# A change to a kernel

A Trainium2 kernel in raw Bass. Each change is traced through the code before it is run; then its result is given, and at the end why.

## The inputs

From the reference program:

~~~python
D_MODEL = 1024
BATCH = 1
SEQ = 512
DEPTH = 2
D_NSA = 512
D_LRU = 512
D_CONV = 512
D_MIX = D_NSA + D_LRU + D_CONV
HEAD_DIM = 64
N_HEADS = D_NSA // HEAD_DIM
N_KV = 2
N_REP = N_HEADS // N_KV
KV_W = N_KV * HEAD_DIM
L_CMP = 32
S_CMP = 16
CMP_HIDDEN = 256
L_SLC = 64
K_SEL = 16
WINDOW = 512
Q_BLOCK = 128
N_BRANCH = 3
ROPE_THETA = 10000.0
LRU_BLOCKS = 8
LRU_BLOCK_W = D_LRU // LRU_BLOCKS
LRU_CONV = 4
LRU_C = 8.0
CONV_K = 31
EPS = 1e-6
NEG = -1e30
FORCE = 1e4
COL_SIZES = (D_NSA, KV_W, KV_W, KV_W, KV_W, KV_W, KV_W, N_HEADS * N_BRANCH,
             D_NSA, D_LRU, D_LRU, D_CONV, D_CONV, D_CONV)
N_IN = D_NSA * 2 + KV_W * 6 + N_HEADS * N_BRANCH + D_LRU * 2 + D_CONV * 3
GRID_W = 64
MEM_LEN = 256
NEG_2 = -1e30
A_HEADS = 8
A_KV_HEADS = 2
B_HEADS = 8
B_KV_HEADS = 2
B_WINDOW = 128
C_HEADS = 8
C_Q_RANK = 256
C_KV_RANK = 128
C_NOPE = 64
C_ROPE = 32
C_V = 64
D_HEADS = 8
D_WIN_R = 8
D_WIN_C = 16
X_HEADS = 4
X_HEAD_DIM = 128
IN_AB = sum(AB_SIZES)
def setup_inputs(seed=0):
    out = dict(first_inputs(seed))
    for name, value in second_inputs(seed + 1).items():
        if name != "x":
            out[name + "_2"] = value
    return out
def setup_inputs(seed=0):
    import zlib
    import numpy as np
    out = dict(_drawn_inputs(seed))
    spreads = {}
    factors = {'norm_g': 3.485,
     'b_gate': 8.0,
     'cmp_pos': 8.0,
     'lru_b_a': 8.0,
     'lru_b_i': 8.0,
     'conv_dw_b': 3.587,
     'conv_ln_g': 6.511,
     'conv_ln_b': 7.163,
     'g_mix_2': 3.475,
     'g_qa_2': 8.0,
     'g_ka_2': 8.0,
     'sink_b_2': 64.0,
     'g_cq_2': 8.0,
     'g_ckv_2': 8.0,
     'rpb_d_2': 6.407,
     'g_xq_2': 7.287,
     'g_mem_2': 4.42}
    for name, (base, spread) in spreads.items():
        noise = np.random.default_rng([zlib.crc32(name.encode()), seed]).standard_normal(out[name].shape)
        drawn = base * np.exp(spread * noise) if base else spread * noise
        out[name] = __import__('jax').numpy.asarray(drawn.astype(out[name].dtype))
    for name, factor in factors.items():
        out[name] = (out[name] * factor).astype(out[name].dtype)
    return out
~~~

## The kernel

This version passes the check below. Parts that the changes do not touch are left out, as marked.

~~~python
from contextlib import ExitStack
import numpy as np
import concourse.bass as bass
from concourse import mybir
F32 = mybir.dt.float32
F32R = mybir.dt.float32r
I32 = mybir.dt.int32
ALU = mybir.AluOpType
ACT = mybir.ActivationFunctionType
AX = mybir.AxisListType
P = 128
T = 512
NT = T // P
D = 1024
DC = D // P
LAYERS = 2
HD = 64
N_CMP = 31
CMP_PAD = 32
L_CMP = 32
S_CMP = 16
CONV_K = 31
LRU_K = 4
FF = 2816
FC = FF // P
FH = FC // 2
MEM = 256
EPS = 1e-6
NEG = -1e30
GRID = 64
CUT = 4
SLOT = CUT * P
RAW_RING = 7
SPLIT_RING = 4
PAIRS = {"NSA": 2, "AB2": 2, "D2": 2, "C2": 2, "X2": 1}
TURN_LAG = {1: 2, 2: 1}
VALUE_LAG = {1: 3, 2: 2}
LN_TILES = 44
NEXT_SPLIT = 10
LOW_LAG = 2
E_RING = 8
PT_RING = 4
SCORES = (1, 2, 3, 0)
GATE_CHUNKS = (2, 2, 4)
WARM_END = {"NSA": 0, "AB2": 4, "D2": 1, "C2": 1, "X2": 2}
WARM_TURN = {"NSA": {}, "AB2": {0: 2}, "D2": {0: 2}, "C2": {0: 2}, "X2": {0: 2}}
SUMS = 32
TAPS = {"A": [0, 0, 0, 6, 5] + 3 * [1, 2, 6, 8, 4],
        "B": [1, 0, 4, 3, 0, 5, 0, 0, 0, 2, 0, 6, 2, 6, 0, 3, 3, 5, 6, 4, 0]}
COLS = dict(zip(
    ("q", "k_c", "v_c", "k_s", "v_s", "k_w", "v_w", "g", "z_nsa", "u_lru", "z_lru", "glu_a", "glu_b", "z_conv"),
    np.cumsum([0, 512, 128, 128, 128, 128, 128, 128, 24, 512, 512, 512, 512, 512]).tolist()))
LATENT_ORDER = (("uq", 0), ("uq", 1), ("qc", 0), ("kc", 0), ("vc", 0), ("qc", 1), ("qc", 2), ("kc", 1), ("vc", 1), ("qc", 3), ("kc", 2),
                ("vc", 2), ("kc", 3), ("vc", 3))
HEAD_KINDS = ("q", "z_nsa", "qn", "qr")
class Strip:
    def __init__(self, part, kind, idx, weight, layer, col, chunks, operand, width=P, cols=T, twice=False, stat=None):
        self.part, self.kind, self.idx, self.weight, self.layer = part, kind, idx, weight, layer
        self.col, self.width, self.chunks, self.operand, self.cols = col, width, chunks, operand, cols
        self.twice, self.stat = twice, stat
        self.whole = kind in ("cmp1", "cmp2")
        self.columns = np.arange(col, col + width)
        if kind in HEAD_KINDS:
            first = col - P * idx + HD * idx
            self.columns = np.concatenate([np.arange(first, first + HD), np.arange(first + 4 * HD, first + 5 * HD)])
class Piece:
    def __init__(self, at, k, m, w, strip):
        self.at, self.k, self.m, self.w, self.strip = at, k, m, w, strip
        self.whole = strip.whole
        self.pool = not self.whole and not (strip.part[0] in ("XK", "XV") and k)
def plan():
    strips = []
    def add(*a, **k):
        strips.append(Strip(*a, **k))
    for l in range(LAYERS):
        for c in range(4):
            for kind in ("z_lru", "u_lru", "glu_b", "glu_a", "z_conv"):
                add(("A", l), kind, c, "w_in", l, COLS[kind] + P * c, DC, ("h1", l))
        b = [("k_c", 0), ("v_c", 0), ("q", 0), ("q", 1), ("c", 0, 0), ("q", 2), ("c", 0, 1), ("q", 3), ("d", 0), ("k_s", 0),
             ("c", 1, 0), ("v_s", 0), ("c", 1, 1), ("k_w", 0), ("d", 1), ("v_w", 0), ("g", 0),
             ("z_nsa", 0), ("z_nsa", 1), ("z_nsa", 2), ("z_nsa", 3)]
        for kind, *i in b:
            if kind == "c":
                add(("B", l), "cmp1", tuple(i), "cmp_w1", (l, i[0]), P * i[1], 16, ("cmp", l, i[0]), cols=2 * N_CMP)
            elif kind == "d":
                add(("B", l), "cmp2", i[0], "cmp_w2", (l, i[0]), 0, 2, ("hid", l, i[0]), width=HD, cols=2 * N_CMP, twice=True)
            else:
                add(("B", l), kind, i[0], "w_in", l, COLS[kind] + P * i[0], DC, ("h1", l))
        for c in range(4):
            add(("PW", l), "pw2", c, "conv_w_pw2", l, P * c, 4, ("un", l))
        for c in range(DC):
            add(("OUT", l), "resid", c, "w_out", l, P * c, 12, ("mix", l), stat=("h1", l + 1) if l + 1 < LAYERS else ("h2", 0))
    for l in range(LAYERS):
        if l == 0:
            add(("AB", 0), "kr", 0, "w_in_ab_2", 0, 768 + 512, DC, ("h2", l))
            add(("AB", 0), "kn", 0, "w_in_ab_2", 0, 512, DC, ("h2", l))
            for m, kind in ((0, "qn"), (1, "qr")):
                for c in range(4):
                    add(("AB", 0), kind, c, "w_in_ab_2", 0, 768 * m + P * c, DC, ("h2", l))
                add(("AB", 0), "v", m, "w_in_ab_2", 0, 768 * m + 640, DC, ("h2", l))
            for c in range(DC):
                add(("OUT2", l), "resid", c, "w_out_ab_2", 0, P * c, DC, ("mix2", l), stat=("h3", l))
        else:
            for c in range(2):
                add(("DN", 0), "cq", c, "w_in_cd_2", 0, P * c, DC, ("h2", l))
            add(("DN", 0), "ckv", 0, "w_in_cd_2", 0, 256, DC, ("h2", l))
            add(("DN", 0), "krope", 0, "w_in_cd_2", 0, 384, DC, ("h2", l))
            strips[-1].columns = 384 + np.tile(np.arange(32), 4)
            for kind, col in (("qd", 416), ("kd", 928), ("vd", 1440)):
                for c in range(4):
                    add(("DN", 0), kind, c, "w_in_cd_2", 0, col + P * c, DC, ("h2", l))
            for kind, i in LATENT_ORDER:
                query = kind in ("uq", "qc")
                add(("C", 0), kind, i, "w_uq_2" if query else "w_ukv_2", 0, 0, 2 if query else 1, ("cq",) if query else ("ckv",))
                first, wide, heads = {"uq": (HD, 96, 4), "qc": (0, 96, 2), "kc": (0, P, 2), "vc": (HD, P, 2)}[kind]
                strips[-1].columns = np.concatenate([wide * h + first + np.arange(P // heads) for h in range(heads * i, heads * i + heads)])
            for c in range(DC):
                add(("OUT2", l), "resid", c, "w_out_cd_2", 0, P * c, DC, ("mix2", l), stat=("h3", l))
        for c in range(4):
            add(("XK", l), "xk", c, "w_xkv_2", l, P * c, DC, ("mem", l), cols=MEM)
# ... lines 121 to 172 left out
def build(nc, stream, x_in, mem_in, pos_in, par_in, const_in, extra_in, lruw_in, bias_in, out, counts):
    STRIPS, PIECES, _ = plan()
    new = {}
    first_pass = counts is None
    with ExitStack() as ctx:
# ... lines 178 to 191 left out
        def after(topic, key=None):
# ... lines 193 to 232 left out
        def strip_bank(n):
            return bank[2 if n == 2 else 7 if n in LAST_GATE.values() else n % 2]
# ... lines 235 to 431 left out
        for part, name in FACTOR.items():
# ... lines 433 to 435 left out
            elif part[0] == "XQ":
                FACTOR_STRIP[name] = (rng[0] - 1, 0), (rng[0], 6), rng[0]
            elif part == ("A", 0):
                FACTOR_STRIP[name] = (rng[2], 0), (rng[2], 5), rng[0]
            else:
                FACTOR_STRIP[name] = (rng[0], 7), (rng[1], 4), rng[0]
        SOURCE = {}
        for s in STRIPS:
            if s.stat is not None:
                SOURCE.setdefault(s.stat, {})[s.idx] = s.n
        def op_free(name, c):
            kind, l = name
            if name in (("h1", 1), ("h2", 0)):
                i = 0 if kind == "h1" else 1
                return STRIPS[part_range(STRIPS, ("OUT", i))[-1]].pieces[0] if c < 4 else last_of(part_range(STRIPS, ("PW", i))[-1])
            if name == ("h2", 1):
                return last_of(part_range(STRIPS, ("FF", 0, 1))[-1])
            if kind == "h3":
                return STRIPS[part_range(STRIPS, ("OUT2", l))[-1]].pieces[c // 4]
            if kind == "h4":
                return last_of(part_range(STRIPS, ("XQ" if c < 4 else "XO", l))[-1])
            return None
        EARLY = {}
        for name, cs in ((("h1", 1), (4, 5, 6)), (("h2", 0), (4, 5, 6)), (("h2", 1), range(7)), (("h4", 0), range(4)), (("h4", 1), range(4))):
            for c in cs:
                EARLY[SOURCE[name][c]] = name, c
        for l in range(LAYERS):
            for part in ("XK", "XV"):
                for n in part_range(STRIPS, (part, l)):
                    EARLY[n] = ("h3", l), STRIPS[n].idx + (0 if part == "XK" else 4)
        GAINS = {"h1": "norm_g", "h2": "g_mix", "h3": "g_xq", "h4": "g_ffn"}
        def left_over(name):
            return [c for c in range(DC - 1) if (name, c) not in EARLY.values()]
        DEFER = {PROGRAM[i][1] for i in range(len(PROGRAM) - 1) if PROGRAM[i][0] == "strips" and PROGRAM[i + 1][0] == "norm"
                 and PROGRAM[i][1][0] in ("OUT", "XO", "DOWN")}
        BEFORE_ATTENTION = {PROGRAM[i][1] for i in range(len(PROGRAM) - 1) if PROGRAM[i][0] == "strips" and PROGRAM[i + 1][0] == "end"
                            and PROGRAM[i][1][0] != "PW"}
        FOLLOWS = {}
        for i, step in enumerate(PROGRAM):
            if step[0] == "attend":
                FOLLOWS[step[1]] = next(part_range(STRIPS, st[1])[0] for st in PROGRAM[i:] if st[0] == "strips")
        DRAIN = {"NSA": ((), (0, 0), (), (0, 0, 1, 1, 1, 1)),
                 "AB2": ((0, 0), (0, 0, 0, 0, 1), (), (1, 1, 1, 1, 1, 0, 1)),
                 "C2": ((0, 0), (0, 0, 0, 0, 1), (), (1, 1, 1, 1, 1, 0, 1)),
                 "D2": ((0,), (0, 1), (), (1,)),
                 "X2": ((), (), (), (0, 0, 1, 1))}
        TURNS = [s.n for s in STRIPS if s.kind in ("v_s", "v_w", "v", "vd", "vc", "xv")]
        for i, n in enumerate(TURNS):
            STRIPS[n].turn = i
        ATT, Y_GROUP, at_tile, at_group = {}, {}, 0, 0
        held, turned = {}, {}
        for step in PROGRAM:
            if step[0] == "attend":
                ts = tiles(step[1])
                family = {"NSA": ("mix", step[1][1]), "X2": ("mix3", step[1][1]), "AB2": ("mix2", 0)}.get(step[1][0], ("mix2", 1))
                for t in ts:
                    t["a"], t["g"] = at_tile, at_group
                    n = at_tile - ts[0]["a"]
                    t["bank"] = SCORES[n % len(SCORES)]
                    t["held"] = held.get(t["bank"])
                    held[t["bank"]] = at_tile
                    t["first"], t["last"] = t["pos"] == 0, t["pos"] == t["size"] - 1
                    t["out"], t["out_held"] = (6, at_group - 1) if step[1][0] == "NSA" else (6 + at_group % 2, at_group - 2)
                    t["turn"] = 4 + n % 2
                    if PAIRS[step[1][0]] == 2:
                        third = t["out"] if step[1][0] != "NSA" else 7 if n >= LN_TILES else 4
                        t["turn"] = (4, 5, third, 4 if third != 4 else 5)[n % 4]
                    t["turn_held"] = turned.get(t["turn"])
                    turned[t["turn"]] = at_tile
                    at_tile += 1
                    at_group += t["last"]
                    for c in t["chunks"]:
                        Y_GROUP[family, c] = t["g"]
                ATT[step[1]] = ts
        def groups_of(part):
            n = 2 * PAIRS[part[0]]
            return [[ATT[part][i + j:i + j + 2] for j in range(0, n, 2)] for i in range(0, len(ATT[part]), n)]
        def lags_of(part):
            return TURN_LAG[PAIRS[part[0]]], VALUE_LAG[PAIRS[part[0]]]
        def moments_of(part, s):
            n = 2 * PAIRS[part[0]]
            return range(n * s, n * s + n)
        def steps_of(part):
            return len(groups_of(part)) + VALUE_LAG[PAIRS[part[0]]] + 2 - PAIRS[part[0]]
        def in_group(groups, s):
            return groups[s] if 0 <= s < len(groups) else []
        ENDS = 0
        for i, step in enumerate(PROGRAM):
            if step[0] == "end":
                PROGRAM[i] = ("end", ENDS)
                ENDS += 1
        def split_topic(p):
            return "weights_split_pool" if PIECES[p].pool else "weights_split"
        SLOT_OF, BEFORE_IN_SLOT, used = {}, {}, [None] * SPLIT_RING
        for p, q in enumerate(PIECES):
            if not q.whole:
                SLOT_OF[p] = len(SLOT_OF) % SPLIT_RING
                BEFORE_IN_SLOT[p] = used[SLOT_OF[p]]
                used[SLOT_OF[p]] = p
        def last_of(n):
            return STRIPS[min(n, len(STRIPS) - 1)].pieces[-1]
        def XV(h):
            return temp[:, (6 * T + MEM * h):(6 * T + MEM * h + MEM)]
        def mixed(name, k):
            return ybuf[:, mixed_chunk(name, k), :]
        def mixed_chunk(name, k):
            if name[0] == "mix":
                return (4, 0, 8)[k // 4] + k % 4
            return (k + 4) % 8 if name == ("mix2", 1) else k
        def extras(part):
            ex = {}
            def at(i, *stage):
                ex.setdefault(i, []).append(stage)
            kind = part[0]
            if kind == "NSA":
                l = part[1]
                at(8, "ln_sum", l)
                at(10, "ln_mean", l)
                at(12, "ln_spread", l)
                for c in range(4):
                    at(14 + c, "ln_centre", l, c)
                    at(37 + c, "ln_scale", l, c)
                    at(72 + c // 2, "ln_silu", l, c)
                    at(74 + c // 2, "ln_split", l, c)
                    at(48 + c, "split", ("mix", l), c)
                at(6, "gate_taken", l)
                at(72, "gate_silu", l)
                at(30, "ln_var", l)
                at(32, "ln_factor", l)
                at(35, "ln_spread_factor", l)
                for j in range(3):
                    at(18 * (j + 1) + 9, "split", ("mix", l), 4 + j)
            elif kind == "AB2":
                for k in range(7):
                    at(8 * (k + 1) + 8, "split", ("mix2", 0), k)
            elif kind == "D2":
                for g in range(2):
                    at(8 * g + 10, "bias_load", g)
                    for h in range(2):
                        at(8 * g + 14 + h, "bias_scale", g, 2 * g + h)
            elif kind == "C2":
                for k in range(6):
                    at(18 + k, "split", ("mix2", 1), k)
                at(32, "split", ("mix2", 1), 6)
            elif kind == "X2":
                for k in range(2):
                    at(16 + k, "split", ("mix3", part[1]), k)
            return ex
        LN_MEAN, LN_V, LN_R, LN_T = small[:, 76:80], small[:, 64:68], small[:, 68:72], small[:, 72:76]
        def sums_of(name):
            m, f = name[0] == "mem", name[0] == "first"
            a = 64 + 12 * (m or f)
            n = (MEM if m else T) // P
            if f:
                buf, total = [u_conv[:, 0, PAD:], u_conv[:, 1, PAD:]], u_conv[:, 2, PAD:]
            else:
                buf, total = (mem_sq, mem_sq_sum) if m else (sq, sq_sum)
            return (buf, total, n, 4 * (m or f),
                    small[:, a:a + n], small[:, a + 4:a + 4 + n], small[:, a + 8:a + 8 + n])
        def turn_src(s):
            if s.kind == "v_s" or s.kind == "v" and s.idx == 0:
                return vraw[0], (0, 1)
            if s.kind == "v":
                return tmp(9), (2, 3)
            if s.kind == "v_w":
                return vraw[1], (2, 3)
            if s.kind == "vd":
# ... lines 603 to 709 left out
        def _(pe):
# ... lines 711 to 739 left out
            def strip(n, fresh, between, held=None):
# ... lines 741 to 743 left out
                if n > 2:
                    pe.wait_ge(*taken(n - 1 if n in LAST_GATE.values() else n - 2))
# ... lines 746 to 851 left out
            def attend(part):
                ts, between = ATT[part], extras(part)
                steps = DRAIN[part[0]]
                def scores(pair):
                    for t in pair:
                        if t["held"] is not None:
                            pe.wait_ge(*after("maxed", t["held"]))
                    if part[0] == "C2" and pair is first:
                        pe.wait_ge(*after("rope_keys", 0))
                    if pair[0]["cmp"]:
                        for b in range(NT):
                            for x, y in ((0, 0), (0, 1), (1, 0)):
                                for t in pair:
                                    dst = score_bank(t)[:, CMP_PAD * b:CMP_PAD * b + CMP_PAD]
                                    ins = pe.matmul(dst, t["q"][b][x], t["k"][y], start=(x + y == 0), stop=(x == 1))
                                    if x == 1 and b == NT - 1:
                                        ins.then_inc(*mark("scores", t["a"]))
                        return
                    if part[0] == "C2":
                        for x, y in ((0, 0), (0, 1), (1, 0)):
                            for t in pair:
                                pe.matmul(score_bank(t), t["q"][x], t["k"][y], start=(x + y == 0), stop=False)
                        for x, y in ((0, 0), (0, 1), (1, 0)):
                            for t in pair:
                                ins = pe.matmul(score_bank(t), t["more"][0][x], t["more"][1][y], start=False, stop=(x == 1))
                                if x == 1:
                                    ins.then_inc(*mark("scores", t["a"]))
                        return
                    for x, y in ((0, 0), (0, 1), (1, 0)):
                        for t in pair:
                            ins = pe.matmul(score_bank(t), t["q"][x], t["k"][y], start=(x + y == 0), stop=(x == 1))
                            if x == 1:
                                ins.then_inc(*mark("scores", t["a"]))
                def turn(t):
                    a = t["a"]
                    if t["turn_held"] is not None:
                        pe.wait_ge(*after("probs_copied", t["turn_held"]))
                    if t["turn"] == t["out"] and t["out_held"] >= 0:
                        pe.wait_ge(*after("outputs_taken", t["out_held"]))
                    if t["turn"] == 7 and part[0] == "NSA":
                        pe.wait_ge(*after("ln_scaled", (part[1], 3)))
                    warm(t["turn"], WARM_TURN[part[0]].get(a - ts[0]["a"], 0))
                    pe.wait_ge(*after("probs", a))
                    for b in range(1 if t["cmp"] else len(t["pv"])):
                        ins = pe.transpose(bank[t["turn"]][:, P * b:P * b + P], E[a % E_RING][:, P * b:P * b + P], ident)
                    ins.then_inc(*mark("probs_turned", a))
                def value(t, b):
                    a, r = t["a"], t["r"]
                    out = bank[t["out"]]
                    last = b == len(t["pv"]) - 1
                    if t["cmp"]:
                        v, qs = t["pv"][b]
                        ins = pe.matmul(out[HD * r:HD * r + HD, qs], v, PT[a % PT_RING][:, 0:P], start=(b == 0), stop=False)
                    else:
                        dst = out[HD * r:HD * r + HD, t["qs"]] if t["width"] == HD else out[:, P * r:P * r + P]
                        ins = pe.matmul(dst, t["pv"][b], PT[a % PT_RING][:, P * b:P * b + P], start=t["start"] and b == 0, stop=t["stop"] and last)
                    if last:
                        ins.then_inc(*mark("values", a))
                def values(pair):
                    for t in pair:
                        pe.wait_ge(*after("probs_copied", t["a"]))
                        if t["first"] and t["out_held"] >= 0:
                            pe.wait_ge(*after("outputs_taken", t["out_held"]))
                        if t["first"] and t["size"] == 4:
                            pe.wait_ge(*after("probs_copied", t["a"] + 2))
                    blocks = range(len(pair[0]["pv"]))
                    if pair[0]["width"] == HD:
                        for b in blocks:
                            for t in pair:
                                value(t, b)
                    else:
                        for t in pair:
                            for b in blocks:
                                value(t, b)
                groups = groups_of(part)
                first = groups[0][0]
                turn_lag, value_lag = lags_of(part)
                for s in range(steps_of(part)):
                    for pair in in_group(groups, s):
                        scores(pair)
                    if part[0] == "NSA" and s + 1 < len(GATE_CHUNKS):
                        for _ in range(GATE_CHUNKS[s + 1]):
# ... lines 934 to 948 stand in the diff
                drain(part, steps[3])
            def extra_stage(kind, l, c=None):
                if kind in ("ln_sum", "ln_var"):
                    if kind == "ln_sum":
                        pe.wait_ge(*taken(LAST_GATE[l]))
                    pe.wait_ge(*after("ln_added" if kind == "ln_sum" else "ln_squares", l))
                    for i in range(NT):
                        ins = pe.matmul(bank[7][:, i:i + 1], u_conv[:, 0, PAD + P * i:PAD + P * i + P], C("ones")[:, 0:1], start=True, stop=True)
                    ins.then_inc(*mark(kind, l))
                elif kind in ("ln_spread", "ln_spread_factor"):
                    pe.wait_ge(*after("ln_mean" if kind == "ln_spread" else "ln_factor", l))
                    f = LN_MEAN if kind == "ln_spread" else LN_R
                    for i in range(NT):
                        ins = pe.matmul(bank[7][:, P * i:P * i + P], f[:, i:i + 1].to_broadcast([P, P]), ident, start=True, stop=True)
                    ins.then_inc(*mark(kind, l))
            def rope_src(s):
                return RAW(s.n)
            def pe_end(k, part):
                pe.drain().then_inc(*mark("part_ended_pe", ("P", k)))
                warm(7, WARM_END[part[0]])
                if part[0] == "NSA":
                    gate = LAST_GATE[part[1]]
                    begun[gate] = strip(gate, False, {})
                    for _ in range(GATE_CHUNKS[0]):
                        next(begun[gate])
                pe.wait_ge(*after("part_ended_act", ("A", k)))
                pe.wait_ge(*after("part_ended", ("D", k)))
            seen = set()
            pe.wait_ge(*after("par_in", 0))
            for _ in range(3):
                pe.matmul(bank[7][:, :], par[:, 0:P], par[:, 0:T], start=True, stop=True)
            for at, step in enumerate(PROGRAM):
                kind = step[0]
                if kind == "strips":
                    rng = run_of(step[1])
                    for n in rng:
                        between = {}
                        for name, ((n1, k1), (n2, k2), _) in FACTOR_STRIP.items():
                            if n == n1:
                                between[k1] = lambda name=name: factor_sum(name)
                            if n == n2:
                                between[k2] = lambda name=name: factor_spread(name)
                        if step[1] == ("AB", 0) and n == rng[2]:
                            between[0] = first_spread
                        if step[1] == ("AB", 0) and n == rng[1]:
                            warm(4, 1)
                        for _ in begun.pop(n, None) or strip(n, STRIPS[n].operand not in seen, between):
                            pass
                        seen.add(STRIPS[n].operand)
                        stages(n, rng, side, late)
                    flush(rng, side, late)
                elif kind == "attend":
                    attend(step[1])
                elif kind == "end":
                    pe_end(step[1], next(later[1] for later in PROGRAM[at:] if later[0] == "attend"))
                elif kind == "final":
                    factor_sum(("final", 0))
                    factor_spread(("final", 0))
        @block.scalar
        def _(act):
            state = {"split": 0}
            def split_to(p_end):
                while state["split"] <= min(p_end, len(PIECES) - 1):
                    p = state["split"]
                    state["split"] += 1
                    if PIECES[p].whole:
                        continue
                    m, w, j = PIECES[p].m, PIECES[p].w, SLOT_OF[p]
                    act.wait_ge(*after(f"weights_in{p % RAW_RING}", p))
                    if BEFORE_IN_SLOT[p] is not None:
                        act.wait_ge(*after("weights_used", BEFORE_IN_SLOT[p]))
                    act.activation(w_hi[:, j, 0:m * w], w_raw[:, p % RAW_RING, 0:m * w], ACT.Copy
                                   ).then_inc(*mark("weights_high", p))
            def high(name, k, src, scale=1.0):
                act.activation(operand(name, k)[0], src, ACT.Copy, scale=scale).then_inc(*mark("operand_high", (name, k)))
            def square(name, c, src):
                buf, total, nt, _, _, _, _ = sums_of(name)
                if c >= 3:
                    act.wait_ge(*after("squares_added", (name, c - 2)))
                act.activation(total if c == 0 else buf[c % 2], src, ACT.Square).then_inc(*mark("squares", (name, c)))
# ... lines 1029 to 1173 left out
            def attend(part):
# ... lines 1175 to 1190 left out
                def copy(t):
# ... lines 1192 to 1195 left out
                    if a >= PT_RING:
                        act.wait_ge(*after("values", a - PT_RING))
                    n = P * (1 if t["cmp"] else len(t["pv"]))
                    act.activation(PT[a % PT_RING][:, 0:n], bank[t["turn"]][:, 0:n], ACT.Copy).then_inc(*mark("probs_copied", a))
                groups = groups_of(part)
                turn_lag, _ = lags_of(part)
                for s in range(steps_of(part)):
                    if NEXT_SPLIT in moments_of(part, s):
                        split_to(last_of(FOLLOWS[part] + 1))
                    to_exp = [t for pair in in_group(groups, s) for t in pair]
                    to_copy = [t for pair in in_group(groups, s - turn_lag) for t in pair]
                    if PAIRS[part[0]] == 1:
# ... lines 1208 to 1321 left out
        def _(dve):
# ... lines 1323 to 1635 left out
            def attend(part):
# ... lines 1637 to 1689 left out
                def output(t):
                    g, w = t["g"], t["width"]
                    dve.wait_ge(*after("values", t["a"]))
# ... lines 1693 to 1700 left out
                groups = groups_of(part)
                _, value_lag = lags_of(part)
                for s in range(steps_of(part)):
                    if NEXT_SPLIT in moments_of(part, s):
                        split_to(last_of(FOLLOWS[part] + 1))
                    now, before = in_group(groups, s), in_group(groups, s - 1)
                    if PAIRS[part[0]] == 1:
                        for t in [t for pair in now for t in pair][:1]:
                            maxed(t)
                        for t in [pair[1] for pair in in_group(groups, s - value_lag - 1)]:
# ... lines 1711 to 1716 left out
                    else:
# ... lines 1718 to 1723 left out
                        for t in [pair[1] for pair in in_group(groups, s - value_lag)]:
# ... lines 1725 to 2049 left out
~~~

## The check

Each version is built for the chip and then run in the instruction-level simulator with its race detector on. The run must end, and the outputs must be finite and agree with the reference within bounds. A version can fail by a data race, a semaphore race, a deadlock, NaN or inf, wrong values, a read of memory that it has not written, or a refusal by the build. The simulator fills memory that was never written with NaN and refuses most reads of bytes that still belong to an earlier tile.

## Change 1, to the kernel above

~~~diff
--- before.py
+++ after.py
@@ -934,15 +934,11 @@
                             next(begun[LAST_GATE[part[1]]])
                     if 0 <= s - len(groups) < 3:
                         drain(part, steps[s - len(groups)])
-                    if PAIRS[part[0]] == 2:
-                        for pair in in_group(groups, s - value_lag):
-                            values(pair)
                     for pair in in_group(groups, s - turn_lag):
                         for t in pair:
                             turn(t)
-                    if PAIRS[part[0]] == 1:
-                        for pair in in_group(groups, s - value_lag):
-                            values(pair)
+                    for pair in in_group(groups, s - value_lag):
+                        values(pair)
                     for i in moments_of(part, s):
                         for stage in between.get(i, ()):
                             extra_stage(*stage)
~~~

### Trace

1. The diff has one hunk, inside the step loop of `attend` on the tensor queue. For `PAIRS == 2` parts it moves `values(pair)` for group `s - value_lag` from before `turn(t)` of group `s - turn_lag` to after it. For `PAIRS == 1` (X2) the values were already after the turns, so that order is unchanged. The places touched include PSUM banks 4 to 7, the `PT` and `E` rings, and the topics `values`, `probs`, `probs_turned`, `probs_copied`, `outputs_taken` and, for NSA turns in bank 7, `ln_scaled`. No shape, index or tile plan changes.

2. X2 first. With `PAIRS` 1 the old text ran turns and then values under `if PAIRS[part[0]] == 1`. The new text emits the same sequence, so X2 alone gives nothing to follow.

3. Numbers for the other parts. `TURN_LAG[2]` is 1 and `VALUE_LAG[2]` is 2. `groups_of` takes n = 2 * 2 = 4 tiles per group, as two pairs. In step s the new order is scores of group s, turns of group s-1, then values of group s-2. For a part whose first tile is a0:
 - s=0: scores a0..a0+3; nothing turned or valued.
 - s=1: turns a0..a0+3; no values.
 - s=2: turns a0+4..a0+7, then values a0..a0+3. The old order had these values first.

4. Turn banks come from `t["turn"] = (4, 5, third, 4 if third != 4 else 5)[n % 4]`. In NSA with n < 44, `third` is 4, so the banks run 4, 5, 4, 5. Tile 6 then has bank 4 and `turn_held` 4; tile 7 has bank 5 and `turn_held` 5. In AB2, C2 and D2 `third` is the output bank, so tile n=7 has bank 4 and is held by n=4. Every four-tile group thus holds a tile whose turn reuses a bank from its own group.

5. Question: can the turns of s=1 complete? In NSA tile 2 executes `pe.wait_ge(*after("probs_copied", t["turn_held"]))` with `turn_held` 0. The copy of tile 0 is on the scalar queue, and its gate `if a >= PT_RING` is false for a=0. It needs only tile 0's turn, already issued. Tile 3 likewise waits on the copy of tile 1. The step gets through, unless a printed line says otherwise, and none does.

6. Question: can the turns of s=2 complete? In NSA with a0 = 0, tile 4 waits on `probs_copied` of tile 2 and tile 5 on that of tile 3. Both copies have a < 4 and pass. Tile 6 waits on `probs_copied` of tile 4. The copy of tile 4 on the scalar queue has a = 4, so it executes `act.wait_ge(*after("values", a - PT_RING))`, that is, values of tile 0. That mark comes only from `ins.then_inc(*mark("values", a))` in `value`, on the tensor queue, and tile 0's values are now issued in s=2 behind the turn of tile 6. The tensor queue's wait holds everything behind it.

7. The cycle is: tensor queue at turn(6) waits for copy(4); copy(4) waits for values(0); values(0) is behind turn(6). In the old order values(0..3) preceded turn(4), and their own waits (`probs_copied` 0 to 3, with a+2 = 2 for a size-4 group) were satisfiable, so the cycle was absent.

8. Could the scalar side escape? `PT_RING = 4` is a constant, and the wait stands directly before the activation that writes `PT`. Lines 1192 to 1195 are not printed, but they sit ahead of that wait and cannot remove it. The Trainium skill's PSUM page states that MATMULs start and complete in program order; its text on LDWEIGHTS pulled ahead concerns weight loads only and would not bring a matmul past a wait.

9. If NSA is not first in the program, the same holds for AB2, D2 and C2. Tile index a0+7 waits for the copy of a0+4, which waits for values of a0, issued later in the same step. A global a0 above 0 only makes `a >= PT_RING` true earlier. A middle step, such as s=5, shows the same shape: turn(19) or turn(18) waits for copy(16), which needs values(12), again behind it.

10. Other effects of the move: the `turn == out` tile waits on `outputs_taken` of group g-2, whose values in a size-4 group are from step s-1, so that wait would be satisfiable. `E_RING = 8` is not tightened. The order of banks 6 and 7 keeps its waits. No race is met before the stall, since each turn here has its own waits for the bank it writes and the probabilities it reads.

11. Weighing: the stall in step 2 of the first paired attention part depends on no timing, as each link is a fixed wait and a queue position. No printed line yields a race or wrong value first. The forecast is a deadlock between the tensor and scalar queues.

Verdict before the run: it deadlocks (chance of passing: 2 in 100).

### Result

The version deadlocked.

~~~text
DeadlockException: Deadlock detected!
simulate(): machine quiescent with 24 timeline(s) still parked — deadlock:
  core 0 I-15484: parked on SemWait { wait: SyncWait { sync_type: semaphore, id: 132, ant_name: Some("s_values"), wait_mode: sem_ge_imm, wait_value: Some(1), wait_reg: None }, receive_overhead_ns: 8 }
  core 0 I-20398: parked on SemWait { wait: SyncWait { sync_type: semaphore, id: 133, ant_name: Some("s_ln_sum"), wait_mode: sem_ge_imm, wait_value: Some(1), wait_reg: None }, receive_overhead_ns: 7 }
  core 0 I-247: parked on SemWait { wait: SyncWait { sync_type: semaphore, id: 216, ant_name: Some("s_weights_split_pool"), wait_mode: sem_ge_imm, wait_value: Some(71), wait_reg: None }, receive_overhead_ns: 0 }
  core 0 I-24944: parked on SemWait { wait: SyncWait { sync_type: semaphore, id: 202, ant_name: Some("s_ln_centred"), wait_mode: sem_ge_imm, wait_value: Some(1), wait_reg: None }, receive_overhead_ns: 35 }
[cut]
~~~

## Trying a fix

Steps 6 and 7 found this: the wait on s_values for 1 is tile 4's copy waiting for tile 0's values. The cut list shows no tensor wait. A repair must issue values(0) and values(1) before turn(6) and turn(7), so turns and values alternate by pair, needing no larger PT_RING.

~~~diff
--- before.py
+++ after.py
@@ -935,9 +935,10 @@
                     if 0 <= s - len(groups) < 3:
                         drain(part, steps[s - len(groups)])
-                    for pair in in_group(groups, s - turn_lag):
-                        for t in pair:
-                            turn(t)
-                    for pair in in_group(groups, s - value_lag):
-                        values(pair)
+                    for i in range(PAIRS[part[0]]):
+                        for pair in in_group(groups, s - turn_lag)[i:i + 1]:
+                            for t in pair:
+                                turn(t)
+                        for pair in in_group(groups, s - value_lag)[i:i + 1]:
+                            values(pair)
                     for i in moments_of(part, s):
                         for stage in between.get(i, ()):
~~~

Turn(6) or turn(7) now waits for copy(4) or copy(5), whose values(0) and values(1) are already issued; later steps repeat this, and X2 keeps its order. Slices cover empty groups at both ends. The new risk is an output bank: were groups of two tiles used, turn(6) could wait on outputs of tiles 2 and 3, still behind it. Left-out vector lines could also take outputs before probabilities. Groups of four look likelier, so passing is favoured. Chance of passing: 80 in 100.

The patched version passed the check.

The pass bears out the cycle; no chip ran the patched version. The patch cures it and keeps `PT_RING` at 4, but gives up part of the change: the first pair's values precede the second pair's turns. "A repair must issue values(0) and values(1) before turn(6)" is too strong: the cycle needs only values(0) before turn(6) and values(1) before turn(7), and that only while `PT_RING` is 4 and tiles 6 and 7 are turned in the banks of tiles 4 and 5. The forecast guessed at left-out lines for tiles per output and the vector order; the pass shows no stall from either.

## Why change 1 failed

The deciding rule comes from the code: a ring of 4 with a wait on the fourth tile back, a turn that waits for the copy of an earlier tile of its own group because it reuses that tile's bank, and an in-order queue. Before the change, values(0..3) preceded turn(4), so the values that release each slot of `PT` were issued before any turn that depended on the slot's next copy.

A chip would likely hang too (not run): the waits are in the program, and the Trainium skill's page on hangs names unsatisfiable semaphore waits as a cause.

The trace in hindsight. Step 6 decided it, with the banks from step 4, and step 7 closed the cycle. Step 8 named the unprinted lines before the wait in `copy` and took them to leave it in force, and step 5 assumed nothing unprinted holds back the first copies; neither the deadlock nor the pass of the patched version contradicts them. Step 9's link for tile a0+7 is also met by the patched version, which issues the values of a0 before that turn.

To carry over. When producer and consumer blocks on one in-order queue are swapped, follow each ring wait on the other engine (here `PT_RING` against group size and lag) and check that the instruction it needs is issued before the first wait that depends on it.
